# A change to a kernel

A Trainium2 kernel in Tile. Each change is traced through the code before it is run; then its result is given, and at the end why.

## The inputs

From the reference program:

~~~python
D_MODEL = 2048
BATCH = 1
SEQ = 256
DEPTH = 1
CHUNK = 64
LEFT_CHUNKS = 8
BAND = (LEFT_CHUNKS + 1) * CHUNK
MEM_LEN = 256
A_HEADS = 16
A_HEAD_DIM = 64
A_WIDTH = A_HEADS * A_HEAD_DIM
MAX_REL = 128
B_HEADS = 16
QK_NOPE = 128
QK_ROPE = 64
V_HEAD = 128
Q_LORA = 512
KV_LORA = 512
ROPE_THETA = 10000.0
B_WIDTH = B_HEADS * V_HEAD
Q_BLOCK = 128
X_HEADS = 4
X_HEAD_DIM = D_MODEL // X_HEADS
D_FF = 5504
N_BRANCH = 2
IN_SPLITS = (A_WIDTH, 2 * A_WIDTH, 3 * A_WIDTH, 3 * A_WIDTH + Q_LORA,
             3 * A_WIDTH + Q_LORA + KV_LORA + QK_ROPE)
IN_COLS = 3 * A_WIDTH + Q_LORA + KV_LORA + QK_ROPE + N_BRANCH * D_MODEL
ALPHA = (2.0 * DEPTH) ** 0.25
BETA = (8.0 * DEPTH) ** -0.25
LN_EPS = 1e-5
RMS_EPS = 1e-6
NEG_INF = -1e30
kernel_name = 'hybrid_chunked_mla_macaron_deepnorm'
~~~

The reference program's inputs, by name, type and shape:

~~~text
x: float32 [1, 256, 2048]
mem: float32 [1, 256, 2048]
ffn1_w_in: float32 [1, 2048, 11008]
ffn1_w_out: float32 [1, 5504, 2048]
ln_ffn1_g: float32 [1, 2048]
ln_ffn1_b: float32 [1, 2048]
w_in: float32 [1, 2048, 8256]
gate_bias: float32 [1, 4096]
rel_bias: float32 [1, 16, 257]
q_a_norm: float32 [1, 512]
w_q_b: float32 [1, 512, 3072]
kv_a_norm: float32 [1, 512]
w_kv_b: float32 [1, 512, 4096]
w_o_a: float32 [1, 1024, 2048]
w_o_b: float32 [1, 2048, 2048]
w_out: float32 [1, 2048, 2048]
ln_mix_g: float32 [1, 2048]
ln_mix_b: float32 [1, 2048]
mem_ln_g: float32 [1, 2048]
mem_ln_b: float32 [1, 2048]
w_xq: float32 [1, 2048, 2048]
w_xkv: float32 [1, 2048, 4096]
w_xo: float32 [1, 2048, 2048]
ln_x_g: float32 [1, 2048]
ln_x_b: float32 [1, 2048]
ffn2_w_in: float32 [1, 2048, 11008]
ffn2_w_out: float32 [1, 5504, 2048]
ln_ffn2_g: float32 [1, 2048]
ln_ffn2_b: float32 [1, 2048]
~~~

## The kernel

This version passes the check below. Parts that the changes do not touch are left out, as marked.

~~~python
import math
from contextlib import ExitStack, nullcontext
import concourse.bass as bass
import concourse.tile as tile
from concourse import mybir
from concourse.masks import make_identity
from concourse._compat import with_exitstack
F32 = mybir.dt.float32
F32R = mybir.dt.float32r
I32 = mybir.dt.int32
U16 = mybir.dt.uint16
AF = mybir.ActivationFunctionType
ALU = mybir.AluOpType
AX = mybir.AxisListType
PSUM = bass.MemoryType.PSUM
P = 128
S = 256
D = 2048
KT = D // P
D_FF = 5504
NF = D_FF // P
NG = D_FF // 512
F_SPLIT = (24, 19)
SUMS_IN = {2: ("X0", 0), 4: ("X0", 1), 6: None}
AT_FIRST = 4, 6
SUMS_OUT = ({3: ("X1", 0), 5: ("X1", 1), 7: ("X0", 0), 9: ("X0", 1)},
            {3: ("X1", 0), 5: ("X1", 1), 7: ("X0", 0)})
SUMS_GATE, AT_GATE = {**SUMS_IN, 5: ("F", 0)}, ((2, 4, 5, 6), (2, 4, 5, 6), (2, 4, 6), (2, 4, 6))
ORDER_GATE = (0, 2, 1, 4, 5, 3, 6, 7)
# ... lines 30 to 39 stand in the diff
X_HEADS, X_DIM = 4, 512
LORA = 512
MAX_REL = 128
ALPHA = 2.0 ** 0.25
LN_EPS = 1e-5
RMS_EPS = 1e-6
NEG = -1e30
MAGIC = 0x5F3759DF
UNITS = 2
SOON, NEAR, LATE = 400, 100, -400
WARM = 9
HEADS = ("H4", "H5", "X2", "X3")
KEYS = ("X0", "X1", "X2", "X3")
VALUES = ("T0", "T1", "T2", "X0")
QUERIES = ("T2", "T2", "X0", "X1")
PASSES = ((0, 0), (0, 1), (1, 0))
VEC = {}
_n = 0
for _name, _w in (
    ("ln_ffn1_g", KT), ("ln_ffn1_b", KT), ("ln_mix_g", KT), ("ln_mix_b", KT),
    ("mem_ln_g", KT), ("mem_ln_b", KT), ("ln_x_g", KT), ("ln_x_b", KT),
    ("q_a_norm", 4), ("kv_a_norm", 4),
):
    VEC[_name] = (_n, _w)
    _n += _w
N_VEC = _n
GB = ["ln_ffn1", "ln_mix", "ln_x", "ln_ffn2"]
class Act:
    def __init__(self, blocks):
        self.blocks = blocks
    def both(self, kt):
        return self.blocks[kt // 4][:, kt % 4, :, :].rearrange("p a s -> p (a s)")
    def at(self, half, kt):
        return self.blocks[kt // 4][:, kt % 4, half, :]
    def blk(self, half, kt0, n):
        assert kt0 // 4 == (kt0 + n - 1) // 4
        return self.blocks[kt0 // 4][:, kt0 % 4:kt0 % 4 + n, half, :]
class Sums:
    def __init__(self, ap, tags, stage=None):
        self.ap, self.m, self.tags, self.stage = ap, ap.shape[1] // 4, tags, stage
class Kernel:
    def __init__(self, ctx, tc, t, out):
        self.tc, self.nc, self.t, self.out = tc, tc.nc, t, out
        def pool(name, bufs=1, **kw):
            return ctx.enter_context(tc.tile_pool(name=name, bufs=bufs, **kw))
        self.const = pool("const")
        self.wraw = pool("wraw", 3)
        self.whi = pool("whi", UNITS)
        self.wlo = pool("wlo", UNITS)
        self.blocks = pool("blocks")
        self.res = pool("res")
        self.work = pool("work", 4)
        self.small = pool("small", 4)
        self.ps_mm = pool("ps_mm", 4, space=PSUM)
        self.ps_at = pool("ps_at", 4, space=PSUM)
        self.items = []
        self.uid = 0
        self.chain = self.sent = self.last_hi = self.ln_act = None
        self.cut = self.early = False
    def name(self, s):
        self.uid += 1
        return f"{s}_{self.uid}"
    def block(self, tag, shape=(P, 8, S), dt=F32):
        return self.blocks.tile(list(shape), dt, tag=tag, name=self.name(tag))
    def act(self, tags):
        return Act([self.block(g, (P, 4, 2, S), F32R) for g in tags])
# ... lines 106 to 110 left out
        return self.small.tile([P, n], dt, tag=tag, name=self.name(tag), **({"bufs": bufs} if bufs else {}))
# ... lines 112 to 114 left out
        return self.ps_at.tile([P, 512], F32, tag="at", name=self.name("at"))
# ... lines 116 to 126 left out
    def weave(self, main, side, prio=SOON):
        for i in range(len(main) + 1):
            for f in side.get(i, ()):
# ... lines 130 to 132 left out
    def run(self):
        queue = [w if isinstance(w, (tuple, Sums)) else (w, None) for _, ws, _, _ in self.items for w in ws]
        ready, nxt, live = [], 0, 0
# ... lines 136 to 149 left out
        def load(i):
# ... lines 151 to 176 left out
        for fn, ws, held, prio in self.items:
            need = done + len(ws)
            while nxt < len(queue) and ahead(need, held):
                live += slots(queue[nxt])
                ready.append(load(nxt))
                highs.append(self.last_hi)
                nxt += 1
            got = [ready.pop(0) for _ in ws]
# ... lines 185 to 209 left out
    def mm_wide(self, ps, w, x, kts=range(KT), c=0):
        n = len(kts)
        hi, lo = ([v[:, c + j * P:c + (j + 1) * P] for j in range(n)] for v in w)
        for j, kt in enumerate(kts):
            self.nc.tensor.matmul(ps, hi[j], x.both(kt), start=(j == 0), stop=False)
# ... lines 215 to 345 left out
    def ln_steps(self, ln, st, x):
        def steps(tt):
# ... lines 348 to 350 left out
            def quarters(qs):
                def fn():
                    if tt == 0 and qs[0] == 0:
                        x["T"] = self.act(["T0", "T1", "T2", "T3"])
# ... lines 355 to 358 left out
    def gb_apply(self, i, h, qs=range(4)):
        nc = self.nc
        for q in qs:
            cs = slice(q * 512, (q + 1) * 512)
            g, b = self.w2(), self.w2()
            nc.gpsimd.dma_start(g, self.t["gb"][i, 0:1, cs].to_broadcast([P, 512]))
            nc.gpsimd.dma_start(b, self.t["gb"][i, 1:2, cs].to_broadcast([P, 512]))
# ... lines 366 to 386 left out
    def start(self):
        nc, t = self.nc, self.t
        xT = self.act(["T0", "T1", "T2", "T3"])
# ... lines 390 to 393 left out
        xr = self.block("H0", (P, KT // 2, S)), self.block("H1", (P, KT // 2, S))
        v = [xr[k // 4][:, k % 4 * 2:k % 4 * 2 + 2, :] for k in range(KT // 2)]
# ... lines 396 to 399 left out
        for k in range(KT // 2):
            raw = self.raw_tile()
            src = t["ffn1_w_in"][0, :, k * 2048:(k + 1) * 2048]
            n = (512, 1024, 2048)[min(k, 2)]
            for c in range(0, 2048, n):
                nc.sync.dma_start(raw[:, c:c + n], src[:, c:c + n])
            if k + 1 < KT // 2:
                x_load(nc.sync, k + 1)
            for i in range(0, 2, 1 if k == 0 else 2):
                m = 1 if k == 0 else 2
                hi, lo = (xT.blk(a, 2 * k + i, m) for a in (0, 1))
                if k == 0:
                    nc.vector.tensor_copy(hi, v[k][:, i:i + m, :])
                    nc.vector.tensor_tensor(lo, v[k][:, i:i + m, :], hi.bitcast(F32), ALU.subtract)
                else:
                    self.split(v[k], hi, lo)
            if k in AT_FIRST:
                if not qs:
                    qs.update((a, self.group_tile(1)) for a in range(4))
                self.forms_step(fx, SUMS_IN, k, lambda: xT, False)()
                t4 = self.weight_sums(raw, 512, self.block("H5", (P, 2048)))
                w = self.halves(raw[:, 512:], *self.unit()), self.halves(
                    t4, *(self.block(g, (P, 2048), F32R) for g in SUM_HOME[0]))
                self.mm_sums(ps, qs, w, 512, xT, fx[k], 2 * k, k == AT_FIRST[0], k == AT_FIRST[-1])
                continue
            w = self.unit()
            for c in range(0, 2048, 512 if k == 0 else 1024):
                d = c + (512 if k == 0 else 1024)
                self.split(raw[:, c:d], w[0][:, c:d], w[1][:, c:d])
            self.mm_pair(ps, w, 512, xT, (2 * k, 2 * k + 1), k == 0, k == KT // 2 - 1)
        return xT, (ps, qs, fx)
    def load_rest(self):
        nc, t = self.nc, self.t
        with self.tc.issue_after(self.last_load.ins):
            for tt in range(2):
                nc.sync.dma_start(self.h[tt], t["x"][tt])
            nc.sync.dma_start(self.vecs, t["vecs"])
    def rotation(self):
        r = self.w2((P, 2, S))
        self.nc.gpsimd.dma_start(r, self.t["rope"])
        return r
    def raw_tile(self):
        return self.wraw.tile([P, 2048], F32, tag="raw", name=self.name("raw"))
    def unit(self):
        return (self.whi.tile([P, 2048], F32R, tag="hi", name=self.name("hi")),
                self.wlo.tile([P, 2048], F32R, tag="lo", name=self.name("lo")))
    def ffn(self, tag, xT, st, first=None, steps=None, late=None, before=None, tags=None):
        t = self.t
        f0 = bank = 0
        turn = None
        fx = {}
        for half, nf in enumerate(F_SPLIT):
            hid, fh, homes = Act([]), {}, SUMS_OUT[half]
            end = half == len(F_SPLIT) - 1
            form = lambda c, fh=fh, homes=homes, hid=hid: self.forms_step(fh, homes, c, lambda: hid)
            for g in range(-(-nf // 4)):
                j, n = f0 // 4 + g, min(4, nf - 4 * g)
                qs, ps = {}, {}
                if j == 2 and first is not None:
                    self.add(self.load_rest)
                if j == 0 and first is not None:
                    main, (ps, qs, fx) = [], first
                    self.add(lambda qs=qs: self.shared(qs, 512), prio=SOON)
                elif j == 0 and before:
                    main = self.collect(self.first_group, tag, xT, before, ps, fx)
                else:
                    src = t[tag + "_w_in"][j] if n == 4 else t[tag + "_w_in_r"][0]
                    main = self.collect(self.pair_group, bank, src, n * P, KT, xT, SUMS_IN, fx, ps, qs, None, SUM_HOME + ("H5",))
                if turn and n < 4:
                    turn[5] = turn.pop(6)
                self.weave(main, turn or {}, prio=0)
                for c, (home, _) in homes.items():
                    if home == "X1" and c // 2 == g - 1:
                        self.add(form(c))
                hidden, turn = self.hidden(ps, bank, g, n, hid, qs)
                self.add(hidden, prio=SOON)
                if before and 2 <= j < 6:
                    self.add(lambda q=j - 2: self.gb_apply(2, self.h, (q,)), prio=LATE)
                if j == 0 and first is not None:
                    for c in set(SUMS_IN) - set(AT_FIRST):
                        self.add(self.forms_step(fx, SUMS_IN, c, xT, False))
                bank ^= 1
            if end and late:
                self.add(lambda: setattr(self, "cut", True))
            def out(hid=hid):
                x = lambda: hid
                src = [t[tag + "_w_out"][g, :, f0 * 1024:(f0 + nf) * 1024] for g in range(2)]
                self.out_pair(bank, src[0], 0, nf, x, homes, fh, half == 0, st if end else None,
                              SUM_HOME + ("H5",) if end else SUM_HOME)
                if end:
                    self.out_proj(tag + "_w_out_r", nf, x, False, st, steps, tags, 2, cut=tags is None)
                else:
                    self.out_pair(bank ^ 1, src[1], 1, nf, x, homes, fh, half == 0, None)
            main = self.collect(out)
            side = dict(turn)
            if end and late:
                side[len(main) - 6] = [late]
            for c, (home, k) in homes.items():
                if home == "X0":
                    side[4 + 2 * k] = side.get(4 + 2 * k, []) + [form(c)]
            if not end:
                for i in range(2):
                    side[len(main) - 3 + i] = [self.forms_step(fx, SUMS_IN, tuple(SUMS_IN)[i], xT)]
            self.weave(main, side, prio=0)
            turn = None
            f0 += nf
    def out_pair(self, bank, src, g, nk, x, at, fx, scale, st, sums_in=SUM_HOME):
        nc, h = self.nc, self.h
        ps, qs = {}, {}
        def shared():
            for (tt, a), s in qs["add"].items():
                c = (2 * g + a) * 512
                hs = h[tt][:, c:c + 512]
                if scale:
                    nc.vector.scalar_tensor_tensor(hs, hs, ALPHA, s, ALU.mult, ALU.add)
                else:
                    nc.vector.tensor_tensor(hs, hs, s, ALU.add)
        def finish():
            for tt in range(2):
                for a in range(2):
                    self.finish(tt, 2 * g + a, ps[tt, a], scale and not at, st)
        self.pair_group(bank, src, 512, nk, x, at, fx, ps, qs, shared, sums_in)
        self.add(finish)
    def group_tile(self, j):
        return self.at_tile() if j % 2 else self.mm_tile()
    def group_tiles(self, j):
        return {(tt, g): self.group_tile(j) for tt in range(2) for g in range(2)}
    def pair_group(self, bank, src, n, nk, x, at, fx, ps, qs, then=None, sums_in=SUM_HOME, order=None):
        order = range(-(-nk // 2)) if order is None else order
        sums = [c for c in order if c in at]
        for i, c in enumerate(order):
            kts = range(2 * c, min(2 * c + 2, nk))
            ap = src[:, kts[0] * 2 * n:(kts[-1] + 1) * 2 * n]
            if c in at:
                close = i + 1 < len(order) and order[i + 1] in at
                def fn(w, c=c, close=close):
                    if c == sums[0]:
                        qs.update((a, self.group_tile(bank + 1)) for a in range(4))
                    self.mm_sums(ps, qs, w, n, x(), fx[c], 2 * c, c == sums[0], c == sums[-1], close)
# ... lines 539 to 560 left out
    def first_group(self, tag, xT, before, ps, fx):
        t = self.t
        kept = {}
        def part(tt, g, tags=None, held=0, keep=False, again=False):
            def fn(w=None):
                if keep:
                    kept[g] = w
                w = kept.pop(g) if again else w
# ... lines 569 to 585 left out
    def hidden(self, ps, j, g, n, hid, qs):
# ... lines 587 to 602 left out
        def send():
            for tt in range(2):
                self.send(s[tt], u[tt], n * P)
        def turn():
            hid.blocks += self.act([f"H{g}"]).blocks
            for tt in range(2):
                self.join(s[tt], u[tt], n * P)
                hi, lo = (hid.blk(a, 4 * g, n)[:, :, tt * P:(tt + 1) * P] for a in (0, 1))
                self.split(u[tt].rearrange("p (i q) -> p i q", i=n), hi, lo)
        return product, {2: [send], 6: [turn]}
# ... lines 613 to 623 left out
    def out_proj(self, wname, nk, x, scale, st, steps=None, tags=None, n0=0, other=False, cut=False):
# ... lines 625 to 630 left out
        def part(n, tts, i, ps, tags=None, held=0, keep=False, again=False):
            grp = groups[i]
            def fn(w=None):
                if keep:
                    kept[i] = w
                w = kept.pop(i) if again else w
# ... lines 637 to 668 left out
        held = [sum(g is None for g in tags[:j]) for j in range(5)]
# ... lines 670 to 695 left out
    def send(self, s, u, n):
        return self.nc.sync.dma_start_transpose(self.words(s, n).rearrange("p (b q) -> p b q", q=P), self.words(u, n))
    def join(self, s, u, n, behind=None):
        with self.tc.issue_after((behind or self.next_hi).ins):
            self.nc.scalar.copy(self.words(u, n).rearrange("p (c k) -> p k c", k=2),
                                self.words(s, n).rearrange("p (k c) -> p k c", k=2))
# ... lines 702 to 712 left out
    def mixer(self, xT, st, steps):
# ... lines 714 to 717 left out
        def val(n, tts, g, ps, tags=None, held=0, keep=False, again=False):
            def fn(w=None):
                if keep:
                    kept[g] = w
                w = kept.pop(g) if again else w
# ... lines 723 to 735 left out
        first = self.collect(lambda: self.skewed(
            lambda tt, g, **kw: val(0, (tt,), g, ps, **kw), (),
# ... lines 738 to 741 left out
        second = self.collect(lambda: [val(1, (0, 1), g, ps1) for g in range(4)])
# ... lines 743 to 748 left out
        def gate(n):
# ... lines 750 to 760 left out
            self.pair_group(n % 2, t["w_gate"][n], 512, KT, xT, AT_GATE[n], fx, ps, qs, None, SUM_HOME + ("H5",),
# ... lines 762 to 789 left out
        def lat_send(k):
            def fn():
                for tt in range(2):
                    with self.tc.issue_after(self.last_load.ins):
                        self.sent = self.send(self.lat[:, tt, k, :], self.lu[:, k, tt, :], 512)
            return fn
        def lat_join(k):
            def fn():
                if k == 0:
                    self.c = self.act(["X0", "X2"])
                for tt in range(2):
                    self.join(self.lat[:, tt, k, :], self.lu[:, k, tt, :], 512)
# ... lines 802 to 808 left out
        self.pair_group(0, t["w_lat"][0], 512, KT, xT, SUMS_IN, fx, lps, lqs, None, SUM_HOME + ("H5",))
# ... lines 810 to 814 left out
        def kpe(w):
            both = w[0].rearrange("p (k m) -> p k m", k=KT)
            with self.prio(SOON):
                nc.scalar.copy(both[:, :, 64:], w[1].rearrange("p (k m) -> p k m", k=KT)[:, :, 64:].bitcast(F32))
            rope = self.rotation()
            ps = self.at_tile()
            for kt in range(KT):
                nc.tensor.matmul(ps, both[:, kt, :], xT().both(kt), start=(kt == 0), stop=(kt == KT - 1))
# ... lines 823 to 836 left out
        def a_proj(i, side=((), ())):
# ... lines 838 to 843 left out
            for k in range(2):
                self.add(one(k), t["w_qk"][i, k])
                for f in side[k]:
                    self.add(f)
        def scores(parts, spans_q):
            ps = self.at_tile()
            for c0, tt, nk in spans_q:
                for j, (q, k) in enumerate(parts):
                    nc.tensor.matmul(ps[:, c0:c0 + nk], q[:, tt * P:(tt + 1) * P], k[:, :nk],
                                     start=(j == 0), stop=(j == len(parts) - 1))
            return ps
# ... lines 855 to 864 left out
        def a_scores(i):
            def fn():
                load_rel(i + 1)
                for j in range(2):
                    bias = rel["t"][:, i % 2, j, :]
                    rows = slice(64 * j, 64 * j + 64)
                    ps = scores([(qk[i, 0][rows], qk[i, 1][rows])], CAUSAL)
# ... lines 872 to 881 left out
        def a_send(i):
            def fn():
                for j in range(2):
                    with self.tc.issue_after(self.last_load.ins):
                        self.sent = self.send(sc[i, j], pt[i, j], 3 * P)
            return fn
        def a_join(i):
            return lambda: [self.join(sc.pop((i, j)), pt[i, j], 3 * P, rot_hi[0] if rot_hi else None) for j in range(2)]
        def a_trans(i):
            def fn():
                for j in range(2):
                    pt[i, j] = self.transpose_p(sc.pop((i, j)), (0, P, 2 * P))
# ... lines 894 to 897 left out
        def a_out(i):
            def fn():
# ... lines 900 to 904 left out
                for j in range(2):
                    c = (2 * i + j) * A_DIM
                    pv(ps[64 * j:64 * j + 64], lambda kt: va["t"][:, kt, c:c + A_DIM], pt.pop((i, j)))
# ... lines 908 to 944 left out
        def b_proj(h):
# ... lines 946 to 954 left out
            def fn(w=None):
                if h % 2 == 0:
                    kept[h + 1] = w
                else:
                    w = kept.pop(h)
# ... lines 960 to 965 left out
        def b_scores(h, held):
            def fn():
                ps = scores([(bq.pop((h, 0)), bq.pop((h, 1))),
# ... lines 969 to 984 left out
        def b_send(h):
            def fn():
                with self.tc.issue_after(self.last_load.ins):
                    self.sent = self.send(bsc[h], bpt[h], 3 * P)
            return fn
        def b_join(h):
            return lambda: self.join(bsc.pop(h), bpt[h], 3 * P, bexp[min(h + 2, B_HEADS - 1)])
        def b_out(h):
            def fn():
                if h == 0:
                    oB["t"] = Act([])
                if h % 4 == 0:
                    oB["t"].blocks += self.act([("T2", "T3", "H4", "T1")[h // 4]]).blocks
                ps = self.at_tile()
                pv(ps, lambda kt: bv["t"][:, h // 4 % 2, kt, h % 4 * P:h % 4 * P + P], bpt.pop(h))
                self.split(ps[:, :S], oB["t"].at(0, h), oB["t"].at(1, h))
            return fn
        for i in range(NA):
            side = [[lat_send(0)], [], [lat_join(0)], [lat_join(1)]][2 * i:2 * i + 2] if i < 2 else ([], [])
            if i == 0:
                side[1].append(lat_send(1))
            if i > 1:
                side[0].extend(f(i - 2) for f in (a_send, a_join))
                side[1].append(a_out(i - 2))
            if i + 1 < NA:
                a_proj(i + 1, side)
            else:
                self.items += rope_items[:2]
                for f in side[0]:
                    self.add(f)
                self.items += rope_items[2:]
                for f in side[1]:
# ... lines 1017 to 1058 left out
        def out_b(g):
# ... lines 1060 to 1070 left out
            def send(n):
                def fn():
                    for tt in range(2):
                        v = gates[2 * g + n][:, tt]
                        with self.tc.issue_after(self.last_load.ins):
                            self.sent = self.send(v[:, 1, :], v[:, 0, :], 512)
                return fn
            def turn(n):
                def fn():
                    mix.blocks += self.act([("X0", "X1", "T0", "X3")[2 * g + n]]).blocks
                    for tt in range(2):
                        v = gates[2 * g + n][:, tt]
                        self.join(v[:, 1, :], v[:, 0, :], 512)
# ... lines 1084 to 1086 left out
            self.pair_group(g, t["w_o_b"][g], 512, KT, lambda: oB["t"], AT_YB[g], fb, ps, qs, None,
                            (("H5", "X2"), "X3"))
            self.add(done, prio=SOON)
            if g:
                return {1: [send(0)], 3: [turn(0), send(1)], 5: [turn(1)]}
            return {2: [send(0)], 4: [send(1)], 5: [turn(0)], 6: [turn(1)]}
        main = self.collect(lambda: out_a(0))
        self.weave(main, ends, prio=0)
        out_a(1)
        for c in (2, 4, 6):
            self.add(self.forms_step(fb, SUMS_YB, c, lambda: oB["t"]))
        side = out_b(0)
        last = {}
        main = self.collect(lambda: last.update(out_b(1)))
        self.weave(main, side, prio=0)
        def out():
            for g in range(2):
                self.out_pair(g, t["w_out"][g], g, KT, lambda: mix, (), None, True, st)
        side = self.mem_norm()
        for i, fs in last.items():
            side.setdefault(i, []).extend(fs)
        self.weave(self.collect(out), side, prio=0)
    def mem_norm(self):
        nc, t = self.nc, self.t
        e = self.mem = {}
        def load():
            e["m"] = [self.block(f"T{1 + tt}", (P, D)) for tt in range(2)]
            e["raw"] = [self.block(g) for g in ("T3", "H4")]
            for j in range(2):
                nc.gpsimd.dma_start(e["m"][j], t["mem"][j])
            for j in range(2):
                nc.gpsimd.dma_start(e["raw"][j], t["memT"][:, 8 * j:8 * j + 8, :])
        def stat(tt):
            def fn():
                if tt == 0:
                    e["diag"] = self.w2((P, 4, P))
                    e["ones"] = self.w1((P, P))
                    nc.gpsimd.memset(e["ones"], 1.0)
                st = self.ln_begin()
                with self.tc.issue_after(self.last_lo.ins):
                    for n in range(4):
                        self.ln_piece(st, e["m"][tt], n)
                kept = self.chain
                mean, r, _ = self.ln_scale(st)
                self.chain = kept
                for k, v in enumerate((mean, r)):
                    nc.vector.tensor_scalar(e["diag"][:, 2 * k + tt, :], self.ident, v, None, ALU.mult)
                if tt:
                    e["mT"] = self.act(["H0", "H1", "H2", "H3"])
            return fn
        def spread():
            ps = self.at_tile()
            with self.tc.issue_after(self.last_mm.ins):
                for j in range(4):
                    nc.tensor.matmul(ps[:, j * P:(j + 1) * P], e["ones"], e["diag"][:, j, :], start=True, stop=True)
            e["mr"] = self.w2((P, 2, 1, S))
            nc.scalar.copy(e["mr"].rearrange("p a o s -> p (a o s)"), ps)
        def quarter(q):
            def fn():
                v = e["raw"][q // 2][:, q % 2 * 4:q % 2 * 4 + 4, :]
                for k, op in enumerate((ALU.subtract, ALU.mult)):
                    nc.vector.tensor_tensor(v, v, e["mr"][:, k].to_broadcast([P, 4, S]), op)
                for j in range(4):
                    kt = 4 * q + j
                    nc.scalar.activation(v[:, j, :], v[:, j, :], AF.Identity,
                                         bias=self.vec("mem_ln_b", kt), scale=self.vec("mem_ln_g", kt))
                self.split(v, e["mT"].blk(0, 4 * q, 4), e["mT"].blk(1, 4 * q, 4))
            return fn
        return {0: [load], 2: [stat(0)], 6: [stat(1)], 8: [spread], 9: [quarter(0)], 11: [quarter(1)], 13: [quarter(2)], 14: [quarter(3)]}
    def turned_norm(self, ln, st, x):
        nc, e, got = self.nc, {}, {}
        def scale(tt):
            def fn():
                if tt == 0:
                    x["T"] = self.act(["T0", "T1", "T2", "T3"])
                got[tt] = self.ln_scale(st[tt])
            return fn
        def planes(tt, q):
            def fn():
                if tt == 0:
                    e[q] = self.block(("X2", "X3", "H5", "H4")[q], (P, 2, 2, 512))
                mean, r, nb = got[tt]
                hs = self.h[tt][:, q * 512:(q + 1) * 512]
                nc.vector.tensor_scalar(hs, hs, mean, r, ALU.subtract, ALU.mult)
                with self.tc.issue_after(self.next_hi.ins):
                    self.planes(hs, e[q][:, tt, 0, :], 512)
            return fn
        def send(tt, q):
            def fn():
                v = e[q][:, tt]
                with self.tc.issue_after(self.last_load.ins):
                    self.sent = self.send(v[:, 1, :], v[:, 0, :], 512)
            return fn
        def join(tt, q):
            def fn():
                v = e[q][:, tt]
                self.join(v[:, 1, :], v[:, 0, :], 512)
                f, a = (v[:, i, :].rearrange("p (j c) -> p j c", j=4) for i in range(2))
                for j in range(4):
                    kt = 4 * q + j
                    g, b = self.vec(ln + "_g", kt), self.vec(ln + "_b", kt)
                    if j % 2 == 0:
                        nc.scalar.activation(a[:, j], f[:, j], AF.Identity, bias=b, scale=g)
                    else:
                        nc.vector.tensor_scalar(a[:, j], f[:, j], g, b, ALU.mult, ALU.add)
                self.split(a, *(x["T"].blk(s, 4 * q, 4)[:, :, tt * P:(tt + 1) * P] for s in (0, 1)))
            return fn
        return scale, planes, send, join
    def cross(self, xT, st, norm, steps_out):
        nc, t, e = self.nc, self.t, self.mem
        q, k, v, sc, pt, o, turned = {}, {}, {}, {}, {}, {}, {}
        fq, fv, fx = {}, {}, {}
        m, x = lambda: e["mT"], lambda: o["t"]
        def key(j):
            def fn(w):
                if j == 0:
                    k["t"] = Act([])
                if j % 4 == 0:
                    k["t"].blocks += self.act([KEYS[j // 4]]).blocks
                ps = self.at_tile() if j in (6, 7, 8, 9, 10) else self.mm_tile()
                self.mm_wide(ps, w, m())
                self.split(self.total(ps), k["t"].at(0, j), k["t"].at(1, j))
            self.add(fn, t["w_xk"][j])
        def query(g):
            ps, qs = {}, {}
            def done():
                turned[g] = self.block(("H4", "H5")[g], (P, 2, 2, 512))
                for tt in range(2):
                    for a in range(2):
                        p = qs["add"][tt, a]
                        nc.vector.tensor_tensor(p, p, ps[tt, a], ALU.add)
                        self.planes(p, turned[g][:, a, tt, :], 512)
            def send(tt):
                def fn():
                    for a in range(2):
                        with self.tc.issue_after(self.last_load.ins):
                            self.sent = self.send(qs["add"][tt, a], turned[g][:, a, tt, :], 512)
                return fn
            def join(tt):
                return lambda: [self.join(qs["add"][tt, a], turned[g][:, a, tt, :], 512) for a in range(2)]
            self.pair_group(g, t["w_xq"][g], 512, KT, xT, AT_XQ[g], fq, ps, qs, None,
                            SUM_HOME)
            self.add(done, prio=SOON)
            return {1: [send(0)], 3: [send(1)], 4: [join(0)], 6: [join(1)]}
        def ready(h):
            def fn():
                q[h] = self.act([QUERIES[h]])
                for tt in range(2):
                    with self.tc.issue_after(self.next_hi.ins):
                        self.split(turned[h // 2][:, h % 2, tt, :].rearrange("p (j c) -> p j c", j=4),
                                   *(q[h].blk(a, 0, 4)[:, :, tt * P:(tt + 1) * P] for a in (0, 1)))
            return fn
        def val(g):
# ... lines 1240 to 1248 left out
            self.pair_group(0, t["w_xv"][g], 512, KT, m, AT_XV[g], fv, ps, qs, None,
                            (("T0", "T1"),) if g else SUM_HOME + ("T2",))
            self.add(done, prio=SOON)
        def scores(h):
            def fn():
                ps = self.at_tile()
                for tt in range(2):
                    for j in range(4):
                        for i, (a, b) in enumerate(PASSES):
                            nc.tensor.matmul(ps[:, tt * S:(tt + 1) * S], q[h].at(a, j)[:, tt * P:(tt + 1) * P],
                                             k["t"].at(b, 4 * h + j), start=(j + i == 0), stop=(j == 3 and i == 2))
                sc[h] = self.w2()
                with self.prio(NEAR):
                    self.softmax(sc[h], ((0, S), (S, 2 * S)), src=ps,
                                 scale=float(1.0 / math.sqrt(X_DIM)))
                if h == 2:
                    pt["u"] = self.block("T2", (P, 2, 512))
                pt[h] = self.w2() if h < 2 else pt["u"][:, h - 2, :]
                self.planes(sc[h], pt[h], 512)
            return fn
        def send(h):
            def fn():
                with self.tc.issue_after(self.last_load.ins):
                    self.sent = self.send(sc[h], pt[h], 512)
            return fn
        def join(h):
            def fn():
                s, u = sc.pop(h), pt[h]
                self.join(s, u, 512)
                if h == 2:
                    pt["r"] = self.block("X1", (P, 2, 2, 512), F32R)
                pt[h] = [self.w2(dt=F32R) for _ in range(2)] if h < 2 else [pt["r"][:, h - 2, a, :] for a in (0, 1)]
                self.split(u.rearrange("p (t k c) -> p k t c", t=2, k=2),
                           *(a.rearrange("p (k t c) -> p k t c", t=2, k=2) for a in pt[h]))
            return fn
        def out(h):
            def fn():
                if h == 0:
                    o["t"] = Act([])
                o["t"].blocks += self.act([HEADS[h]]).blocks
                for j in range(4):
                    ps = self.mm_tile() if h > 1 else self.at_tile()
                    for kt in range(2):
                        for i, (a, b) in enumerate(PASSES):
                            nc.tensor.matmul(ps[:, :S], v[h][:, a, kt, j * P:(j + 1) * P],
                                             pt[h][b][:, kt * S:(kt + 1) * S],
                                             start=(kt + i == 0), stop=(kt == 1 and i == 2))
                    self.split(ps[:, :S], o["t"].at(0, 4 * h + j), o["t"].at(1, 4 * h + j))
            return fn
        form_q = lambda c: self.forms_step(fq, SUMS_XQ, c, xT)
        form_v = lambda c: self.forms_step(fv, SUMS_XV, c, m)
        form = lambda c: self.forms_step(fx, SUMS_XO, c, x)
        gb = lambda i: lambda: self.gb_apply(1, self.h, (i,))
        def group(build, side, *args):
            got = {}
            main = self.collect(lambda: got.update(build(*args) or {}))
            self.weave(main, side, prio=0)
            return got
        def both(one, two):
            return {i: one.get(i, []) + two.get(i, []) for i in {*one, *two}}
        def keys(a, b):
            for j in range(a, b):
                key(j)
        scale, planes, nsend, njoin = norm
        group(keys, {0: [scale(0), scale(1)], 1: [planes(0, 0), planes(1, 0)],
                     2: [nsend(0, 0), nsend(1, 0), planes(0, 1)], 3: [planes(1, 1), nsend(0, 1), njoin(0, 0)],
                     4: [nsend(1, 1), njoin(1, 0), planes(0, 2)], 5: [planes(1, 2), nsend(0, 2), njoin(0, 1)],
                     6: [nsend(1, 2), njoin(1, 1), planes(0, 3)], 7: [planes(1, 3), nsend(0, 3), njoin(0, 2)],
                     8: [nsend(1, 3), njoin(1, 2)]}, 0, 8)
# ... lines 1318 to 1326 stand in the diff
            self.out_proj("w_xo_r", KT, x, True, st, steps_out, (
                ("T0", "T1", "early"), ("T2", "T3", "early"), ("H0", "H1", "early"), ("H2", "H3", "early")), 2)
        self.weave(self.collect(all_items), {1: [out(2), out(3), form(2)], 2: [form(4)], 4: [form(6)]}, prio=0)
    def final_steps(self, st):
        nc, t, h = self.nc, self.t, self.h
        e = {}
        def load():
            e["gb"] = [self.block(f"T{j}", (P, D)) for j in range(2)]
            with self.tc.issue_after(self.last_load.ins):
                for j in range(2):
                    nc.sync.dma_start(e["gb"][j], t["gb"][3, j:j + 1, :].to_broadcast([P, D]))
            for q in range(3):
                hs = h[1][:, q * 512:(q + 1) * 512]
                nc.vector.tensor_tensor(hs, hs, e["gb"][0][:, q * 512:(q + 1) * 512], ALU.mult)
        def put(tt, c, n, src, r):
            hs = h[tt][:, c:c + n]
            with self.tc.issue_after(e["last"].ins) if "last" in e else nullcontext():
                got = nc.vector.scalar_tensor_tensor(hs, src, r, e["gb"][1][:, c:c + n], ALU.mult, ALU.add)
            if tt:
                e["last"] = got
            (nc.sync if c // n % 2 else nc.scalar).dma_start(self.out[0, tt * P:(tt + 1) * P, c:c + n], hs)
        def centre(nm):
            hs, g = h[1][:, 3 * 512:], e["gb"][0]
            ps = [self.group_tile(q) for q in range(3)]
            with self.tc.issue_after(self.last_mm.ins):
                for q in range(3):
                    nc.tensor.matmul(ps[q], self.ident, h[1][:, q * 512:(q + 1) * 512], start=True, stop=False)
            diag = self.w1((P, P))
            nc.scalar.mul(diag, self.ident, nm)
            for q in range(3):
                nc.tensor.matmul(ps[q], diag, g[:, q * 512:(q + 1) * 512], start=False, stop=True)
            nc.scalar.activation(hs, hs, AF.Identity, bias=nm)
            nc.gpsimd.tensor_tensor(hs, hs, g[:, 3 * 512:], ALU.mult)
            return ps + [hs]
        def steps(tt):
            def fn():
                if tt:
                    got = {}
                    mean, r, nm = self.ln_scale(st[tt], lambda nm: got.update(v=centre(nm)))
                    for q in (0, 1, 3, 2):
                        n = 256 if q == 2 else 512
                        for c in range(0, 512, n):
                            put(1, q * 512 + c, n, got["v"][q][:, c:c + n], r)
                    return
                mean, r, nm = self.ln_scale(st[tt])
                for q in (3, 0, 1, 2):
                    hs = h[tt][:, q * 512:(q + 1) * 512]
                    nc.vector.scalar_tensor_tensor(hs, hs, mean, e["gb"][0][:, q * 512:(q + 1) * 512],
                                                   ALU.subtract, ALU.mult)
                    put(0, q * 512, 512, hs, r)
            return [fn], [], []
        return load, steps
    def build(self):
        self.setup()
        xT0, ps0 = self.start()
        x = {"T": xT0}
        xT = lambda: x["T"]
        st = [None, None]
        ln = [self.ln_steps(n, st, x) for n in ("ln_ffn1", "ln_mix", "ln_x")]
        self.ffn("ffn1", xT, st, ps0, ln[0], tags=(
            ("T0", "T1", "early"), ("T2", "T3", "early"), ("X0", "X1", "early"), ("X2", "X3", "early")))
        self.mixer(xT, st, ln[0])
        self.cross(xT, st, self.turned_norm("ln_mix", st, x), ln[2])
        load, fin = self.final_steps(st)
        self.ffn("ffn2", xT, st, None, fin, load, ln[2](1))
        for f in fin(1)[0]:
# ... lines 1393 to 1416 left out
def _layout(i):
# ... lines 1418 to 1422 left out
    r["xT"] = x.T.reshape(KT, P, S).transpose(1, 0, 2)
    r["mem"] = mem.reshape(2, P, D)
    r["memT"] = mem.T.reshape(KT, P, S).transpose(1, 0, 2)
# ... lines 1426 to 1432 left out
        at = [*SUMS_OUT[0], *(F_SPLIT[0] // 2 + c for c in SUMS_OUT[1])]
# ... lines 1434 to 1451 left out
    both = np.concatenate([nope(wq[:, :, :NOPE]), nope(wkv[:, :, :NOPE])], 2)
    r["w_nope"] = both.reshape(-1, 2, P, 2 * LORA).transpose(0, 2, 1, 3).reshape(-1, P, 4 * LORA)
# ... lines 1454 to 1461 left out
    r["w_xv"] = _pairs(*_halves(a["w_xkv"][0][:, D:]), 512, AT_XV)
# ... lines 1463 to 1468 left out
    r["gb"] = np.stack([np.concatenate([a[n + "_g"], a[n + "_b"]], 0) for n in GB], 0)
# ... lines 1470 to 1490 left out
~~~

## The check

Each version is built for the chip and then run in the instruction-level simulator with its race detector on. The run must end, and the outputs must be finite and agree with the reference within bounds. A version can fail by a data race, a semaphore race, a deadlock, NaN or inf, wrong values, a read of memory that it has not written, or a refusal by the build. The simulator fills memory that was never written with NaN and refuses most reads of bytes that still belong to an earlier tile. Tile gives a tile its slot at its first write; tiles of one tag take their slots in the order in which the code first writes them, while other ready work may be reordered; a deadlock over slots is found when the kernel is built.

## Change 1, to the kernel above

~~~diff
--- before.py
+++ after.py
@@ -30,10 +30,10 @@
 SUMS_YB = {4: ("T0", 0), 6: ("T0", 1), 2: None}
 AT_YB = (2, 4, 6), (4, 6)
 SUMS_XQ = {4: ("H5", 0), 6: ("H5", 1), 2: None}
-SUMS_XV = {4: ("T3", 0), 6: ("T3", 1), 2: None}
+SUMS_XV = {4: ("T3", 0), 6: ("T3", 1), 2: ("F", 0)}
 SUMS_XO = {2: None, 4: ("H2", 0), 6: ("H2", 1)}
 AT_XQ = (4, 6), (2, 4, 6)
-AT_XV = (2, 4, 6), (4, 6)
+AT_XV = (2, 4, 6), (2, 4, 6)
 SUM_HOME = ("X2", "X3"),
 A_HEADS, A_DIM = 16, 64
 B_HEADS, NOPE, ROPE, V_DIM = 16, 128, 64, 128
@@ -1318,9 +1318,9 @@
         side = group(query, {1: [njoin(0, 3)], 2: [njoin(1, 3), form_q(4)], 4: [form_q(6)], 6: [form_q(2)]}, 0)
         side = group(query, both(side, {4: [form_v(2)]}), 1)
         group(val, both(side, {2: [form_v(4)], 4: [form_v(6)]}), 0)
-        group(keys, {0: [ready(0)], 2: [scores(0), gb(0)], 3: [send(0), ready(1)], 4: [gb(1)], 5: [join(0), scores(1)],
-                     6: [out(0), ready(2), send(1), gb(2)], 8: [join(1)]}, 8, KT)
-        group(val, {1: [out(1), ready(3), scores(2)], 3: [send(2), scores(3), gb(3)], 5: [join(2), send(3)],
+        group(keys, {0: [ready(0)], 2: [scores(0), ready(1)], 3: [send(0), gb(0)], 4: [scores(1)], 5: [join(0), send(1)],
+                     6: [out(0), ready(2), gb(1)], 7: [join(1)], 8: [gb(2)]}, 8, KT)
+        group(val, {0: [out(1)], 1: [ready(3), scores(2)], 3: [send(2), scores(3), gb(3)], 5: [join(2), send(3)],
                     7: [join(3)]}, 1)
         def all_items():
             self.out_pair(1, t["w_xo"][0], 0, KT, x, SUMS_XO, fx, True, st, (("T0", "T1"), "T3"))
~~~

### Trace

1. Hunks in order.
   - `SUMS_XV[2]`: home `None` becomes `("F", 0)`. This touches blocks tag `F` and `fv[2]`.
   - `AT_XV[1]`: (4, 6) becomes (2, 4, 6). This touches the layout of `w_xv` and `pair_group` in `val(1)`: when the four `qs` PSUM tiles start, and the weight sums in T0/T1.
   - Keys 8..15: `ready(1)` moves 3→2, `scores(1)` 5→4, `send(1)` 6→5, `join(1)` 8→7, and the `gb` steps are shuffled. This touches `w2`, the `at` tiles and T2.
   - `val(1)`: `out(1)` moves from 1 to 0. `scores(2)` stays at 1 and `scores(3)` at 3.

2. Home `F`. `SUMS_GATE` has `5: ("F", 0)`, so the tag is already reserved and the gates are done by now. `form_v(2)` runs at position 4 of `query(1)`, before `val(0)`, and fills `fv[2]`. `val(1)` reads the same dictionary. No later printed write claims `F` before that read. The form has a writer and outlives both groups.

3. Host layout. `r["w_xv"] = _pairs(..., 512, AT_XV)` and `pair_group(..., AT_XV[g], ...)` read the same tuple. Both sides therefore gain c = 2 for g = 1. The body of `_pairs` is left out; no disagreement is visible.

4. T2 in the keys group. `QUERIES` gives T2 to heads 0 and 1. Position 2 lists `scores(0)` before `ready(1)`, so the last reader of `q[0]` is written before the new tile. The order is sound.

5. `w2` in the keys group, from `pool("work", 4)`. `scores(0)` takes `sc0` and `pt0`, and `gb(0)` takes two that it soon frees. `scores(1)` at 4 now takes `sc1` and `pt1` ahead of `join(0)` at 5. `join(0)` wants two more, hi and lo. Hi can take the slot of `sc0` once the copy has read it. Lo cannot take `pt0`, which the split still reads. Previously `join(0)` preceded `scores(1)`, so four were enough. Is this a cycle? The copy in `join(1)` needs no new tile and frees `sc1`, so reordering may rescue it. That copy hangs on `next_hi`, whose chain is left out. This stays possible, not certain; the tag choice in `w2` is also not printed.

6. `out(1)` at 0. The weight sums of `val(1)` go to T0/T1 and now start at c = 2 rather than 4. `VALUES` also names T0 and T1. Placing `out(1)` before main item 0 puts its value reads ahead of that new claim. The prefetch bound in `ahead` is left out, but the move points in the safe direction.

7. PSUM `at` in `val(1)`, with `pool("ps_at", 4, space=PSUM)`. The call is `pair_group(0, ...)`, so `ps` is `group_tile(0)`, the mm tiles. At `c == sums[0]`, `qs.update((a, self.group_tile(bank + 1)) for a in range(4))` takes `group_tile(1)`, four `at` tiles. Now `sums[0]` is 2.
   - Before item 0: `out(1)` takes four `at` tiles, freed by its splits.
   - Before item 1: `scores(2)` takes one, freed after its softmax.
   - Item 2: `qs[0..3]` take all four.
   - Before item 3: `scores(3)` runs `ps = self.at_tile()`, a fifth tile.
   
   In the version before, `sums[0]` was 4, so `scores(3)` at 3 came ahead of the `qs` tiles.

8. Does a delay of `scores(3)` cure it? The `qs` tiles accumulate over c = 2, 4 and 6, so they can be released only after item 6, when the shared sums are read into `qs["add"]`. Those are SBUF tiles in the `query` use: `send` gives `qs["add"]` to a DMA, and the Trainium skill's PSUM page says DMA cannot touch PSUM. That code is left out here; the natural source is `w2`. `scores(3)` has already written `sc[3] = self.w2()` in code order before it. Tiles of one tag are first written in that order. So `add` waits for `sc[3]`, `sc[3]` waits for the score matmul, the matmul waits for an `at` slot, and the slot waits for the reads that write `add`. That is a ring.

9. `send(3)` at 5 needs `sc[3]` and becomes `self.sent`. The weight load for c = 7 shares the sync queue behind it. If `load` orders itself on `self.sent` (left out), the c = 7 matmuls cannot finish either.

10. Data races: Tile draws the semaphores and bank dependencies, and no new manual access appears. `join(3)` at 7 still follows `send(3)`. No value or initialisation fault appears in the moved steps, and the engine operands are unchanged.

11. Weighing: the slot ring of steps 7 and 8 comes first and holds on every schedule if `add` lies in `w2`. The `w2` squeeze of step 5 is only possible, and points the same way. The forecast is a slot deadlock in `val(1)`, found when the kernel is built. What could overturn it is the hidden home of `qs["add"]`.

Verdict before the run: it deadlocks (chance of passing: 17 in 100).

### Result

The version deadlocked.

~~~text
DeadlockException: Deadlock detected!
Tile at_2024_13092 (needed by I-13093, InstMatmult from kernel.py::1258) is waiting for a slot of tag 'at' of pool 'ps_at' (bufs=4); all of that tag's slots are held by at_2016_13056, at_2017_13057, at_2018_13058, at_2019_13059.
Tile X1_2039_13206 (needed by I-13207, InstTensorCopy from kernel.py::199) is waiting for a slot of tag 'X1' of pool 'blocks' (bufs=1); all of that tag's slots are held by X1_2005_12976.
If the tiles on a line above must be live at the same time, raise bufs= for their tag or give some of them another tag.
  line 1487, in kernel: with tile.TileContext(nc) as tc:
~~~

## Trying a fix

Step 7 found it: at_2016_13056 to at_2019_13059 are the `qs` tiles, at_2024_13092 is the tile of `scores(3)`. X1_2005_12976 is `q[3]`, which X1_2039_13206, `pt["r"]`, awaits. The new 2 in `AT_XV[1]` set it off; `scores(3)` must precede item 2.

~~~diff
--- before.py
+++ after.py
@@ -1321,5 +1321,5 @@
         group(keys, {0: [ready(0)], 2: [scores(0), ready(1)], 3: [send(0), gb(0)], 4: [scores(1)], 5: [join(0), send(1)],
                      6: [out(0), ready(2), gb(1)], 7: [join(1)], 8: [gb(2)]}, 8, KT)
-        group(val, {0: [out(1)], 1: [ready(3), scores(2)], 3: [send(2), scores(3), gb(3)], 5: [join(2), send(3)],
+        group(val, {0: [out(1)], 1: [ready(3), scores(2)], 2: [scores(3)], 3: [send(2), gb(3)], 5: [join(2), send(3)],
                     7: [join(3)]}, 1)
         def all_items():
~~~

At position 2 the tile of `scores(3)` is first written before the four `qs` tiles, and its softmax frees it without any of them; `q[3]` then releases X1 for `join(2)`. `ready(3)` still precedes it. The order of the `w2` claims of `scores(2)`, `scores(3)` and `gb(3)` is unchanged. The risk is in left-out lines: a slot or ordering dependency of the softmax or the weight prefetch that the first stop hid. That risk looks small. Chance of passing: 85 in 100.

The patched version passed the check.

The run confirms that placing `scores(3)` ahead of item 2 removes the stop; the patched version was not run on a chip. The patch cures the fault for the check and keeps every hunk's aim, giving up only the later place of `scores(3)`, between items 2 and 3. "must precede item 2" is too strong: no run tried a place after the `qs` tiles are released. No hunk was tested alone.

## Why change 1 failed

The deciding rule, slots per tag and first writes in code order, comes from the check's text: a tile written after a full set of the same tag waits until one of that set is released. Before the change `sums[0]` in `val(1)` was 4, so `scores(3)` at 3 came ahead of the `qs` tiles. What keeps the four `qs` tiles from being released is not named by the message; it is likely `w2` order behind `sc[3]`, in lines left out.

On a chip. The build stops while the instructions are being ordered, so no program exists and nothing reaches a chip.

The trace in hindsight. The right cause was reached, decided by step 7, which holds. Step 8's closing link, that `qs["add"]` lives in `w2`, and step 9's condition, that `load` orders itself on `self.sent`, rested on left-out lines; the runs show a stop and its cure but not which link closed it. The X1 wait was not foreseen. The `w2` squeeze of step 5 is no deadlock here: the patched version keeps `scores(1)` ahead of `join(0)` and passed. The homes, the layout and the place of `out(1)` (steps 2, 3 and 6) are in that version too, and the check found no fault in them.

To carry over. When a change makes a long accumulation take a tag's whole set of slots earlier, list every tile of that tag first written between its start and the release of its slots, and ask whether the release of every one of those slots needs any of them: if it does, the build deadlocks, and if not, the first of them only waits. Here moving `sums[0]` from 4 to 2 stepped it ahead of `scores(3)` at 3.
